# A change to a kernel

A Trainium2 kernel in raw Bass. Each change is traced through the code before it is run; then its result is given, and at the end why.

## The inputs

From the reference program:

~~~python
D_MODEL = 1024
BATCH = 1
SEQ = 256
DEPTH = 1
MIX_WIDTH = D_MODEL
PLE_DIM = 256
DA_WIDTH = MIX_WIDTH // 2
DA_HEADS = 4
DA_V_DIM = DA_WIDTH // DA_HEADS
DA_HEAD_DIM = DA_V_DIM // 2
ROT_DIM = DA_HEAD_DIM // 4
ROPE_THETA = 500000.0
Q_BLOCK = 128
HG_WIDTH = MIX_WIDTH - DA_WIDTH
HG_HEADS = 4
HG_KEY_DIM = HG_WIDTH // HG_HEADS
HG_VAL_DIM = HG_WIDTH // HG_HEADS
CHUNK = 64
D_FF = 2816
CONV_WIDTH = 3
EPS = 1e-6
IN_SPLIT_SIZES = (
    DA_HEADS * 2 * DA_HEAD_DIM,
    DA_HEADS * 2 * DA_HEAD_DIM,
    DA_HEADS * DA_V_DIM,
    HG_HEADS * HG_KEY_DIM,
    HG_HEADS * HG_KEY_DIM,
    HG_HEADS * HG_KEY_DIM,
    HG_HEADS * HG_VAL_DIM,
    HG_HEADS * HG_VAL_DIM,
)
IN_COLS = sum(IN_SPLIT_SIZES)
IN_SPLIT_POINTS = tuple(int(c) for c in np.cumsum(IN_SPLIT_SIZES)[:-1])
HEAD_DIM = 64
FOX_HEADS = 8
DSA_HEADS = 8
IDX_HEADS = 8
IDX_DIM = 32
TOPK_MAX = 256
ROPE_FRACTION = 4
N_SUBLAYERS = 3
NORM_EPS = 1e-6
FOX_WIDTH = FOX_HEADS * HEAD_DIM
def setup_inputs(seed=0):
    out = dict(first_inputs(seed))
    for name, value in second_inputs(seed + 1).items():
        if name != "x":
            out[name + "_2"] = value
    return out
def setup_inputs(seed=0):
    import zlib
    import numpy as np
    out = dict(_drawn_inputs(seed))
    spreads = {}
    factors = {'lam_q1': 8.0,
     'lam_k2': 2.871,
     'hg_lb_gamma': 3.599,
     'hg_norm_g': 2.838,
     'ffn_conv_b': 5.91,
     'norm_ple_g': 7.328,
     'ada_b_2': 3.561,
     'norm_g_2': 4.03,
     'fox_f_bias_2': 64.0,
     'fox_qk_g_2': 8.0,
     'dsa_qk_g_2': 8.0}
    for name, (base, spread) in spreads.items():
        noise = np.random.default_rng([zlib.crc32(name.encode()), seed]).standard_normal(out[name].shape)
        drawn = base * np.exp(spread * noise) if base else spread * noise
        out[name] = jnp.asarray(drawn.astype(out[name].dtype))
    for name, factor in factors.items():
        out[name] = (out[name] * factor).astype(out[name].dtype)
    return out
~~~

## The kernel

This version passes the check below. Parts that the changes do not touch are left out, as marked.

~~~python
from contextlib import ExitStack
import numpy as np
import concourse.bass as bass
from concourse import mybir
ALU = mybir.AluOpType
ACT = mybir.ActivationFunctionType
F32 = mybir.dt.float32
F32R = mybir.dt.float32r
I32 = mybir.dt.int32
AXX = mybir.AxisListType.X
P = 128
S = 256
TT = S // P
D = 1024
# ... lines 15 to 20 stand in the diff
TOPK = S // 4
LAMBDA_INIT = 0.2
THETA = 500000.0
IN1, OUT1, FFN1, PLE, PGATE = 0, 16, 20, 53, 54
FFN2, IN2, BRANCH, OUT2, FFN3, CHUNKS = 58, 91, 110, 114, 118, 151
RING = 3
# ... lines 27 to 37 left out
ROWS_B = [("ada_b", 72), ("norm_g", 24), ("c", 8), ("gamma", 16), ("foxg", 2), ("dsag", 2)]
# ... lines 39 to 45 left out
COL_B, NROW_B = offsets(ROWS_B)
# ... lines 47 to 78 left out
def two_blocks(nc, A, out):
    with ExitStack() as ctx:
# ... lines 81 to 85 left out
        def sem(name):
            if name not in sems:
                sems[name] = ctx.enter_context(nc.semaphore(name))
            return sems[name]
        raw = [sb(f"raw{r}", [2048]) for r in range(RING)]
        whi = [sb(f"whi{r}", [2048], F32R) for r in range(RING)]
        wlo = [sb(f"wlo{r}", [2048], F32R) for r in range(RING)]
        adacc = sb("adacc", [512])
        xT = sb("xT", [KT, S])
        hh = sb("hh", [KT, S], F32R)
        hl = sb("hl", [KT, S], F32R)
# ... lines 97 to 103 left out
        colsB = sb("colsB", [NROW_B])
        modT = sb("modT", [72])
# ... lines 106 to 109 left out
        ones = sb("ones", [P])
# ... lines 111 to 118 left out
        def region():
            at = [0]
            def take(*shape):
                n = int(np.prod(shape))
                v = scr[:, at[0]:at[0] + n]
                at[0] += n
                assert at[0] <= SCR, at[0]
                if len(shape) == 2:
                    return v.rearrange("p (a b) -> p a b", b=shape[1])
                if len(shape) == 3:
                    return v.rearrange("p (a b c) -> p a b c", b=shape[1], c=shape[2])
                if len(shape) == 4:
                    return v.rearrange("p (a b c d) -> p a b c d", b=shape[1], c=shape[2], d=shape[3])
                return v
# ... lines 133 to 135 left out
        psW = psX[:, 0:3, :]
        psS = psX[:, 3, :]
# ... lines 138 to 145 left out
        def colB(name, k=0, n=1):
            return colsB[:, COL_B[name] + k:COL_B[name] + k + n]
        eps, zero, one, nlam = (small[:, i:i + 1] for i in range(4))
        halfpi = small[:, 4:5]
# ... lines 150 to 153 left out
        condT = small[:, 32:40]
        ffb = small[0:8, 40:41]
        gmx, gex = small[:, 41:49], small[:, 48:64]
        take = region()
# ... lines 158 to 164 left out
        take = region()
# ... lines 166 to 172 left out
        AT = lf.rearrange("p (t h) s -> p t h s", t=TT)
# ... lines 174 to 180 left out
        hn_sq = at_qk[0].rearrange("p (h s) -> p h s", h=8)[:, 0:4]
        hn_rt = at_qk[0].rearrange("p (h s) -> p h s", h=8)[:, 4:8]
        hn_of = at_qk[1].rearrange("p (h s) -> p h s", h=8)[:, 0:4]
# ... lines 184 to 190 stand in the diff
        dkT, ikT, iqT = take(S), take(S), take(2, S)
        dvt2, iwt = take(TT, 64), take(TT, 8)
        gaS, gbS = take(KT, S), take(KT, S)
        Fc = take(S)
        m_sq, m_rt, m_xn = take(512), take(512), take(512)
        m_p = [take(384) for _ in range(2)]
        m_w = [take(384) for _ in range(2)]
# ... lines 198 to 205 left out
        def chunk_src(w, c0, cols=256):
            return w.rearrange("(k p) n -> p k n", p=P)[:, :, c0:c0 + cols]
        def kview(buf, k):
            return buf[:, :].rearrange("p (k n) -> p k n", k=k)
        sp_, pe_ = nc.sync, nc.tensor
        @block.sync
        def _(sp):
            def load(b, srcs, i=0):
                if b >= RING:
                    sp.wait_ge(sem("lo_ready"), b - 2 + 3 * i)
                for n, (dst, src) in enumerate(srcs):
                    sp.dma_start(dst, src).then_inc(sem(f"raw{b % 3}"), 16)
# ... lines 218 to 225 stand in the diff
            sp.dma_start(con[:, :], A["consts"]).then_inc(sem("con_loaded"), 16)
            n = 0
            rows = {
                "conv_w": A["ffn_conv_w"][0].rearrange("j (k p) -> (j k) p", p=P),
                "conv_b": A["ffn_conv_b"][0].rearrange("(k p) -> k p", p=P),
                "norm_mix": A["norm_mix_g"][0].rearrange("(k p) -> k p", p=P),
                "norm_ffn": A["norm_ffn_g"][0].rearrange("(k p) -> k p", p=P),
# ... lines 233 to 240 left out
            for table, at, dst in ((ROWS_A, COL_A, rowsA), (ROWS_B, COL_B, rowsB)):
                for name, cnt in table:
                    if name in rows:
                        sp.dma_start(dst[at[name]:at[name] + cnt, :], rows[name]).then_inc(small_load, 16)
            for name, key in (("foxg", "fox_qk_g_2"), ("dsag", "dsa_qk_g_2")):
                a = COL_B[name]
                for half in range(2):
                    sp.dma_start(rowsB[a:a + 2, 64 * half:64 * half + 64], A[key][0]).then_inc(small_load, 16)
            load(0, cols(0, A["w_in"][0], IN1_COLS[0][1]))
            sp.dma_start(posi[:, 0, :].bitcast(I32), A["positions"][0].partition_broadcast(P)).then_inc(sem("pos_loaded"), 16)
            for j in (1, 2):
                sp.dma_start(posi[:, j, :].bitcast(I32), A["positions_2"][0].partition_broadcast(P)).then_inc(sem("pos_loaded"), 16)
            for j, name in enumerate(("lam_q1", "lam_k1", "lam_q2", "lam_k2")):
                sp.dma_start(lamr[:, j, :], A[name][0].partition_broadcast(P)).then_inc(sem("pos_loaded"), 16)
            sp.dma_start(ffb, A["fox_f_bias_2"].rearrange("a h -> h a")).then_inc(sem("pos_loaded"), 16)
            load(1, cols(1, A["w_in"][0], IN1_COLS[1][1]))
            sp.dma_start(ptok, A["p"][0, 0].rearrange("(t p) d -> p t d", p=P)).then_inc(sem("p_loaded"), 16)
            for j in range(2, 16):
# ... lines 259 to 309 stand in the diff
                if what == "misc":
                    load(n, [(kview(raw[n % 3], KT)[:, :, at:at + w], chunk_src(wi, c, w)) for at, c, w in MISC[c0]])
                else:
                    load(n, cols(n, wi, c0))
            for j in range(4):
                w = A["w_br_fox_2" if j % 2 == 0 else "w_br_dsa_2"][0]
                load(BRANCH + j, [(kview(raw[(BRANCH + j) % 3], 4), chunk_src(w, 512 * (j // 2), 512))])
# ... lines 317 to 320 left out
            for t in range(TT):
                sp.wait_ge(sem("out_ready"), t + 1)
                sp.dma_start(o_v[:, t, :], xtok[:, t, :]).then_inc(sem("stored"), 16)
            sp.wait_ge(sem("stored"), 32)
        def raw_count(b, i=0):
            extra = sum(len(MISC[m]) - 1 for m in range(2) if b >= IN2 + 6 + m and (b - IN2 - 6 - m) % 3 == 0)
            return 16 * (b // 3 + 1 + extra) + 16 * i
        @block.scalar
# ... lines 329 to 335 stand in the diff
                    act.wait_ge(sem("wt_used"), b - 2 + 3 * i)
                a_.copy(whi[b % 3][:, :], raw[b % 3][:, :]).then_inc(sem("hi_ready"), 1)
            def norm(m, need, p, shift):
                act.wait_ge(sem("x_ready"), need)
                for half in range(2):
                    v = slice(4 * half, 4 * half + 4)
                    a_.activation(nb[:, v, :], xT[:, v, :], ACT.Square).then_inc(sem("sq_ready"), 1)
                act.wait_ge(sem("mean_ready"), m + 1)
                a_.activation(rootv[:, :], psS[:, 0:S], ACT.Sqrt, bias=eps).then_inc(sem("root_ready"), 1)
                if p is None:
                    return
                for k in range(KT):
                    act.wait_ge(sem("hs_ready"), KT * p + k + 1)
# ... lines 349 to 357 left out
            a_.copy(pTh[:, :, :], psW[:, 2, :].rearrange("p (k s) -> p k s", k=2)).then_inc(sem("p_hi"), 1)
            act.wait_ge(sem("reduced"), 1)
            a_.activation(trig[:, :, 1, :], red, ACT.Sin).then_inc(sem("act_set"), 1)
            a_.activation(kr, red, ACT.Abs).then_inc(sem("act_set"), 1)
            act.wait_ge(sem("act_set"), 2)
            a_.activation(trig[:, :, 0, :], kr, ACT.Sin, bias=halfpi, scale=-1.0).then_inc(sem("act_set"), 1)
            act.wait_ge(sem("cols_ready"), 1)
            a_.activation(condT, colB("c", 0, 8), ACT.Silu).then_inc(sem("act_set"), 1)
            act.wait_ge(sem("gam_ready"), 1)
            a_.activation(gex, gex, ACT.Exp).then_inc(sem("act_set"), 1)
            act.wait_ge(sem("lam_ready"), 2)
            a_.activation(lamt[:, 2:4], lamt[:, 0:2], ACT.Exp).then_inc(sem("act_set"), 1)
# ... lines 370 to 398 left out
            def head_norm(tag, src, step, o_ready, per_half):
                for half in range(2):
                    act.wait_ge(sem(o_ready), per_half * (half + 1))
                    a_.activation(hn_sq[:, 2 * half:2 * half + 2, :], src(half), ACT.Square).then_inc(sem(f"{tag}_sq"), 1)
# ... lines 403 to 428 left out
            def ffn(b, f, glu):
                def gate(nb_, i, first):
                    hi(nb_ + 2, i)
                    if glu:
                        act.wait_ge(sem("conv_ready"), FSTEP * f + 1 + i + first)
                    else:
                        act.wait_ge(sem("wt_used"), nb_ + 1 + 3 * i)
                    if f > 0 or first:
                        act.wait_ge(sem("actf_ready"), FSTEP * f + i + first)
                    if glu:
                        a_.activation(f_g, f_t, ACT.Gelu).then_inc(sem("ge_ready"), 1)
                    else:
                        a_.activation(f_g, psW[:, 0, :].rearrange("p (a s) -> p a s", a=2), ACT.Silu).then_inc(sem("ge_ready"), 1)
                def down(nb_, i, first):
                    hi(nb_ + 2, i)
                    act.wait_ge(sem("actf_ready"), FSTEP * f + 1 + i + first)
                    act.wait_ge(sem("wt_used"), nb_ + 1 + 3 * i)
                    a_.copy(oh[:, 0:2, :], f_a).then_inc(sem("fhi_ready"), 1)
                gate(b, 0, 0)
# ... lines 448 to 465 stand in the diff
                hi(b + 34)
            norm(1, 6, 1, lambda k: zero)
            a_.preload_act_table(ACT.Gelu)
            ffn(FFN1, 0, True)
            norm(2, 8, 2, lambda k: zero)
            hi(PLE + 2)
            for j in range(4):
                hi(PGATE + j + 2)
                act.wait_ge(sem("wt_used"), PGATE + j + 1)
                if j >= 2:
                    act.wait_ge(sem("x_ready"), 8 + j - 1)
                a_.activation(f_s[:, j % 2, :], psW[:, j % 3, :], ACT.Sigmoid).then_inc(sem("pg_sig"), 1)
# ... lines 478 to 482 left out
            def head_rms(n, width, post=None):
# ... lines 484 to 486 left out
                a_.activation(m_rt[:, 0:width], psS[:, 0:width], ACT.Sqrt, bias=eps).then_inc(sem("m_root"), 1)
            for j, (what, c0) in enumerate(IN2_COLS):
# ... lines 489 to 506 left out
                elif what == "fv":
                    a_.copy(fvt[:, :, c0 - 1024:c0 - 768], two).then_inc(sem("in2_read_act"), 1)
# ... lines 509 to 517 left out
            def softmax_heads(tag, base):
# ... lines 519 to 531 left out
                for c in range(2):
                    act.wait_ge(sem(f"{tag}_pv"), 4 * c + 4)
                    dst = slice(4 * base + 2 * c, 4 * base + 2 * c + 2)
                    a_.copy(oh[:, dst, :], psA[:, 2 + c, :].rearrange("p (a s) -> p a s", a=2)).then_inc(sem(f"{tag}_ohi"), 1)
# ... lines 536 to 545 left out
            for c in range(2):
                hi(BRANCH + 2 * c + 2)
                hi(BRANCH + 2 * c + 3)
                for t in range(2):
                    act.wait_ge(sem("mg_ready"), 2 * c + t + 1)
                    k = 4 * c + 2 * t
                    a_.copy(hh[:, k:k + 2, :], mg).then_inc(sem("mg_hi"), 1)
# ... lines 553 to 562 left out
        def _(dve):
            v_ = nc.vector
            chain = [0, 0, 0]
            def link(ins):
                chain[0] += 1
# ... lines 568 to 574 stand in the diff
                                 ALU.subtract).then_inc(sem("lo_ready"), 1)
            def norm(m, p, gain, shift):
                dve.wait_ge(sem("root_ready"), m + 1)
                link(v_.reciprocal(rstd[:, :], rootv[:, :]))
                def low(k):
                    dve.wait_ge(sem("hhi_ready"), KT * p + k + 1)
                    v_.scalar_tensor_tensor(hl[:, k, :], nb[:, k, :], shift(k), hh[:, k, :].bitcast(F32),
                                            ALU.add, ALU.subtract).then_inc(sem("hlo_ready"), 1)
                for k in range(KT):
                    dst, s = (nb, "hs_ready") if p is not None else (xT, "x_ready")
                    v_.scalar_tensor_tensor(dst[:, k, :], xT[:, k, :], gain(k), rstd[:, :],
                                            ALU.mult, ALU.mult).then_inc(sem(s), 1)
                    if p is not None and k:
                        low(k - 1)
                if p is not None:
                    low(KT - 1)
            v_.memset(ones1k[:, :], 1.0 / D)
            v_.memset(ones128[:, :], 1.0 / P)
# ... lines 593 to 600 stand in the diff
            v_.tensor_copy(colsB[:, :], psS[:, P:P + NROW_B]).then_inc(sem("cols_ready"), 1)
            dve.wait_ge(sem("x_tr"), 1)
            v_.tensor_copy(xT[:, 0:4, :], accv[:, 0:4, :]).then_inc(sem("x_ready"), 1)
            dve.wait_ge(sem("x_copy"), 1)
            dve.wait_ge(sem("cols_ready"), 1)
            v_.tensor_scalar(subg, colA("subln"), 1.0 - LAMBDA_INIT, None, ALU.mult).then_inc(sem("x_ready"), 1)
# ... lines 607 to 630 left out
            c1 = 6.28125
# ... lines 632 to 637 left out
            for j in range(2):
                v_.tensor_tensor_reduce(lamp[:, j, :], lamr[:, 2 * j, :], lamr[:, 2 * j + 1, :], 1.0, 0.0,
                                        ALU.mult, ALU.add, lamt[:, j:j + 1]).then_inc(sem("lam_ready"), 1)
            dve.wait_ge(sem("act_set"), 5)
# ... lines 642 to 645 left out
            v_.tensor_scalar(omlb, lb, -1.0, 1.0, ALU.mult, ALU.add).then_inc(sem("lb_ready"), 1)
            dve.wait_ge(sem("act_set"), 6)
# ... lines 648 to 677 left out
            def diffs(n):
# ... lines 679 to 689 left out
                B = LEVELS[n - 1]
                H = B // 2
                q, k = (qk[n % 2][:, i, :].rearrange("p (r b s) -> p r b s", r=8, s=B) for i in range(2))
                def rows(x, off):
                    return x.rearrange("p h t s -> p (h t) s")[:, :, off:off + P].rearrange("p r (b s) -> p r b s", s=B)
                f0, f1, b0 = rows(Ef, 0), rows(Ef, 1), rows(Eb, 0)
                nb_ = P // B
# ... lines 697 to 703 left out
            def scaled(n):
# ... lines 705 to 711 left out
                B = LEVELS[n - 1]
# ... lines 713 to 720 left out
            def place(n):
                dve.wait_ge(sem("lev_mm"), n + 1)
                for t in range(TT):
                    src = psA[:, 2 * (n % 2) + t, :].rearrange("p (h s) -> p h s", h=4)
                    if n == 0:
                        dst = AT[:, t, :, P * (1 - t):P * (1 - t) + P]
                    else:
                        dst = AT[:, t, :, P * t:P * t + P]
# ... lines 729 to 798 left out
            for j in range(4):
# ... lines 800 to 802 left out
                v_.tensor_tensor(x, x, psW[:, j % 3, :].rearrange("p (a s) -> p a s", a=2), ALU.add).then_inc(sem("x_ready"), 1)
            gatep = psW[:, 0, :].rearrange("p (a s) -> p a s", a=2)
            upp = psW[:, 1, :].rearrange("p (a s) -> p a s", a=2)
            def conv(f, nb_, i, first):
                dve.wait_ge(sem("wt_used"), nb_ + 1 + 3 * i)
                if first:
                    dve.wait_ge(sem("ge_ready"), FSTEP * f + i + first)
                for t in range(2):
                    def tap(j):
                        if isinstance(i, int):
                            return colsA[:, 22 * j + 2 * (i + first) + t:22 * j + 2 * (i + first) + t + 1]
                        return colsA[:, bass.ds(2 * i + (22 * j + 2 * first + t), 1)]
                    ft = f_t[:, t, :]
                    link(v_.tensor_scalar(ft, gatep[:, t, :], tap(1), tap(3), ALU.mult, ALU.add))
# ... lines 817 to 846 stand in the diff
                if f > 0 or first:
                    dve.wait_ge(sem("flo_ready"), FSTEP * f + i + first)
                v_.tensor_tensor(f_a, f_g, upp, ALU.mult).then_inc(sem("actf_ready"), 1)
            def hidden_lo(f, i, first):
# ... lines 851 to 896 stand in the diff
                        x = xT[:, 4 * c:4 * c + 4, :]
                        v_.tensor_tensor(x, x, accv[:, 4 * c:4 * c + 4, :], ALU.add).then_inc(sem("x_ready"), 1)
                else:
                    for k in range(KT):
# ... lines 901 to 907 stand in the diff
                lo(PGATE + j + 2)
                dve.wait_ge(sem("pg_sig"), j + 1)
                dve.wait_ge(sem("wt_used"), PLE + 1)
                v = slice(2 * j, 2 * j + 2)
# ... lines 912 to 927 stand in the diff
            def normed(n):
                what = IN2_COLS[n][0]
# ... lines 930 to 932 left out
                gain = {"fq": foxg_q, "fk": colB("foxg", 1), "dq": dsag_q, "misc": colB("dsag", 1)}[what]
                dst = {"fq": fqT, "fk": fkT, "dq": dqT}.get(what)
                dst = dkT if dst is None else dst[:, 2 * (n % 2):2 * (n % 2) + 2, :].rearrange("p a s -> p (a s)")
                v_.scalar_tensor_tensor(dst, psW[:, n % 3, 0:w], gain, m_rt[:, 0:w], ALU.mult, ALU.mult).then_inc(sem("in2_read_dve"), 1)
            for j, (what, c0) in enumerate(IN2_COLS):
# ... lines 938 to 940 left out
                if (what, c0) == ("misc", 1):
                    dve.wait_ge(sem("wt_used"), IN2 + j + 1)
                    v_.tensor_scalar(lgs[0][0:8, :], psA[0:8, 0, 0:S], ffb, None, ALU.add).then_inc(sem("ff_x"), 1)
# ... lines 944 to 976 left out
            def out_lo(tag, base):
                for c in range(2):
                    dve.wait_ge(sem(f"{tag}_ohi"), c + 1)
                    dst = slice(4 * base + 2 * c, 4 * base + 2 * c + 2)
# ... lines 981 to 1010 left out
            for c in range(2):
# ... lines 1012 to 1014 left out
                for t in range(2):
# ... lines 1016 to 1020 left out
                    if c or t:
                        dve.wait_ge(sem("mg_hi"), 2 * c + t)
                        dve.wait_ge(sem("mg_lo"), 2 * c + t)
                    v_.tensor_tensor(mg, ga, gb, ALU.add).then_inc(sem("mg_ready"), 1)
                    dve.wait_ge(sem("mg_hi"), 2 * c + t + 1)
                    dve.wait_ge(sem("mg_ready"), 2 * c + t + 1)
                    v_.tensor_tensor(hl[:, k:k + 2, :], mg, hh[:, k:k + 2, :].bitcast(F32),
                                     ALU.subtract).then_inc(sem("mg_lo"), 1)
            for j in range(4):
                lo(OUT2 + j + 2)
                dve.wait_ge(sem("wt_used"), OUT2 + j + 1)
                for t in range(2):
                    k = 2 * j + t
# ... lines 1034 to 1040 stand in the diff
                pe.wait_ge(sem("lo_ready"), b + 1 + 3 * i)
            def mm3(dst, ws, w, xh, xl, start, stop):
                wh, wl = (w(kview(b, ws[1])) for b in (whi[ws[0] % 3], wlo[ws[0] % 3]))
                pe.matmul(dst, wh, xh, start=start, stop=False, skip_group_check=True)
                pe.matmul(dst, wh, xl, start=False, stop=False, skip_group_check=True)
                return pe.matmul(dst, wl, xh, start=False, stop=stop, skip_group_check=True)
# ... lines 1047 to 1051 left out
            def gemm(b, bank, xh, xl, i=0, first=None, done="wt_used"):
                have(b, i)
                for t in range(2):
                    for k in range(KT):
                        if first is not None and t == 0:
                            pe.wait_ge(sem("hlo_ready"), KT * first + k + 1)
                        ins = mm3(bank[:, 256 * t:256 * t + 256], (b, KT), lambda w: w[:, k, P * t:P * t + P],
                                  xh[:, k, :], xl[:, k, :], k == 0, k == KT - 1)
                ins.then_inc(sem(done), 1)
# ... lines 1061 to 1079 left out
            pe.transpose(psS[:, 0:NROW_A], rowsA[0:NROW_A, :], ident[0:NROW_A, 0:NROW_A]).then_inc(sem("ada_sum"), 1)
            pe.transpose(psS[:, P:P + NROW_B], rowsB[0:NROW_B, :], ident[0:NROW_B, 0:NROW_B]).then_inc(sem("cols_tr"), 1)
# ... lines 1082 to 1132 left out
            for n in range(4):
# ... lines 1134 to 1136 left out
                pe.matmul(psW[:, n % 3, :], rotA, x, start=True, stop=True).then_inc(sem("rot1"), 1)
# ... lines 1138 to 1170 left out
            for j in range(4):
                if j == 3:
                    pe.wait_ge(sem("x_ready"), 3)
                gemm(OUT1 + j, psW[:, j % 3, :], oh, ol)
            def down(b, i, f, first):
                have(b, i)
                pe.wait_ge(sem("flo_ready"), FSTEP * f + i + first)
                for o in range(KT):
# ... lines 1179 to 1193 stand in the diff
                for a in range(4):
# ... lines 1195 to 1223 stand in the diff
                for k in range(2):
                    ins = mm3(accv[:, o, :], (PLE, 2), lambda w: w[:, k, P * o:P * o + P], pTh[:, k, :], pTl[:, k, :],
                              o % 2 == 0 and k == 0, k == 1)
            ins.then_inc(sem("wt_used"), 1)
            mean(2)
            for j in range(4):
# ... lines 1230 to 1237 stand in the diff
                pe.wait_ge(sem("m_sq"), n + 1)
                if n:
                    pe.wait_ge(sem("m_root"), n)
                pe.matmul(psS[:, 0:w], mean64, m_sq[:, 0:w], start=True, stop=True).then_inc(sem("m_mean"), 1)
            for j, (what, c0) in enumerate(IN2_COLS):
# ... lines 1243 to 1281 left out
            def softmax_heads(tag, score, v_of, prev):
# ... lines 1283 to 1289 left out
                for h in range(8):
# ... lines 1291 to 1302 left out
                    rows = slice(64 * (h % 2), 64 * (h % 2) + 64)
                    t = h // 2
                    dst = psA[rows, 2 + t // 2, 256 * (t % 2):256 * (t % 2) + 256]
# ... lines 1306 to 1308 left out
            def fox_score(h, bank):
                r = slice(64 * (h % 2), 64 * (h % 2) + 64)
                for qt in range(2):
                    w = P * (qt + 1)
                    dst = bank[:, P * qt:P * qt + w]
# ... lines 1314 to 1344 left out
            for j in range(4):
                b, c, br = BRANCH + j, j // 2, j % 2
                have(b)
                if c:
                    pe.wait_ge(sem("mg_lo"), 2)
# ... lines 1350 to 1354 left out
                ins.then_inc(sem("wt_used"), 1)
            pe.wait_ge(sem("mg_lo"), 4)
            for j in range(4):
# ... lines 1358 to 1364 stand in the diff
                    ins = pe.transpose(psA[:, 2 * t + k // 4, P * (k % 4):P * (k % 4) + P],
                                       xT[:, k, P * t:P * t + P], ident)
                ins.then_inc(sem("out_tr"), 1)
_NAMES = ["x", "p", "positions", "norm_mix_g", "w_in", "lam_q1", "lam_k1", "lam_q2", "lam_k2", "da_subln_g",
          "hg_lb_gamma", "hg_norm_g", "w_out", "norm_ffn_g", "w_ffn_gate", "w_ffn_up", "ffn_conv_w", "ffn_conv_b",
          "w_ffn_down", "norm_ple_g", "w_ple", "w_ple_gate", "final_norm_g", "c_2", "positions_2", "ada_w_2",
# ... lines 1371 to 1387 left out
~~~

## The check

Each version is built for the chip and then run in the instruction-level simulator with its race detector on. The run must end, and the outputs must be finite and agree with the reference within bounds. A version can fail by a data race, a semaphore race, a deadlock, NaN or inf, wrong values, a read of memory that it has not written, or a refusal by the build. The simulator fills memory that was never written with NaN and refuses most reads of bytes that still belong to an earlier tile.

## Change 1, to the kernel above

~~~diff
--- before.py
+++ after.py
@@ -15,6 +15,8 @@
 KT = D // P
 FF = 2816
 FSTEP = FF // 256
+ADA_UNITS = 14
+ADA_GROUPS = (9 * D - 256 * ADA_UNITS) // 512
 EPS = 1e-6
 BIG = -1e30
 PICKED = -3e38
@@ -184,7 +186,7 @@
         take = region()
         f_t, f_g, f_a = take(2, S), take(2, S), take(2, S)
         f_s = take(2, 512)
-        adar = [take(4, 512) for _ in range(2)]
+        adar = [take(2048) for _ in range(2)]
         take = region()
         fqT, fkT, dqT = take(4, S), take(4, S), take(4, S)
         fvt = take(TT, 512)
@@ -218,8 +220,11 @@
             def cols(b, w, c0):
                 return [(kview(raw[b % 3], KT), chunk_src(w, c0))]
             def rows2(b, w, r0):
-                return [(kview(raw[b % 3], 2), w[bass.ds(r0, 256), :].rearrange("(k p) n -> p k n", p=P))]
+                rows = slice(r0, r0 + 256) if isinstance(r0, int) else bass.ds(r0, 256)
+                return [(kview(raw[b % 3], 2), w[rows, :].rearrange("(k p) n -> p k n", p=P))]
             def coldyn(b, w, c0):
+                if isinstance(c0, int):
+                    return cols(b, w, c0)
                 return [(kview(raw[b % 3], KT), w.rearrange("(k p) n -> p k n", p=P)[:, :, bass.ds(c0, 256)])]
             small_load = sem("small_loaded")
             sp.dma_start(xtok, A["x"][0].rearrange("(t p) d -> p t d", p=P)).then_inc(sem("x_loaded"), 16)
@@ -259,51 +264,65 @@
                 load(j, cols(j, A["w_in"][0], IN1_COLS[j][1]))
             for j in range(4):
                 load(OUT1 + j, cols(OUT1 + j, A["w_out"][0], 256 * j))
-            def ada(g, r, first=False):
-                if not first:
-                    sp.wait_ge(sem("ada_used"), 2 * g + r)
-                sp.dma_start(adar[r][:, :, :], A["ada_w_2"][0].rearrange("(k p) n -> p k n", p=P)[
-                    :, 4 * r:4 * r + 4, bass.ds(512 * g, 512)]).then_inc(sem(f"ada{r}_loaded"), 16)
-            def ffn(b, w1, w3, w2, ada0):
-                if ada0 == 0:
-                    sp.wait_ge(sem("x_ready"), 3)
-                    ada(0, 0, True)
+            adaw = A["ada_w_2"][0].rearrange("(k p) n -> p k n", p=P)
+            def ada_unit(u):
+                if not (isinstance(u, int) and u == 0):
+                    sp.wait_ge(sem("ada0_used"), u)
+                c0 = 256 * u if isinstance(u, int) else bass.ds(256 * u, 256)
+                src = adaw[:, :, 256 * u:256 * u + 256] if isinstance(u, int) else adaw[:, :, c0]
+                sp.dma_start(kview(adar[0], KT), src).then_inc(sem("ada0_loaded"), 16)
+            def ada_group(g, r):
+                if r == 0:
+                    sp.wait_ge(sem("ada0_used"), ADA_UNITS + g)
+                elif not (isinstance(g, int) and g == 0):
+                    sp.wait_ge(sem("ada1_used"), g)
+                c0 = 256 * ADA_UNITS + 512 * g
+                src = adaw[:, 4 * r:4 * r + 4, c0:c0 + 512] if isinstance(g, int) else adaw[:, 4 * r:4 * r + 4, bass.ds(c0, 512)]
+                sp.dma_start(kview(adar[r], 4), src).then_inc(sem(f"ada{r}_loaded"), 16)
+            def ffn(b, w1, w3, w2, ada):
                 load(b, cols(b, w1, 0))
                 load(b + 1, cols(b + 1, w3, 0))
-                with sp.Fori(0, 9) as i:
-                    load(b + 2, coldyn(b + 2, w1, 256 * i + 256), i)
-                    if ada0 is not None:
-                        ada(ada0 + i, 1)
-                    load(b + 3, coldyn(b + 3, w3, 256 * i + 256), i)
-                    load(b + 4, rows2(b + 4, w2, 256 * i), i)
-                    if ada0 is not None:
-                        ada(ada0 + 1 + i, 0)
-                last = FSTEP - 1
-                load(b + 29, cols(b + 29, w1, 256 * last))
-                load(b + 30, cols(b + 30, w3, 256 * last))
-                load(b + 31, [(kview(raw[(b + 31) % 3], 2), w2[256 * last - 256:256 * last, :].rearrange("(k p) n -> p k n", p=P))])
-                load(b + 32, [(kview(raw[(b + 32) % 3], 2), w2[256 * last:256 * last + 256, :].rearrange("(k p) n -> p k n", p=P))])
-            ffn(FFN1, A["w_ffn_gate"][0], A["w_ffn_up"][0], A["w_ffn_down"][0], 0)
+                if ada:
+                    ada(0, 0)
+                def step(i):
+                    for n, chunk in enumerate((coldyn(b + 2, w1, 256 * i + 256), coldyn(b + 3, w3, 256 * i + 256),
+                                               rows2(b + 4, w2, 256 * i))):
+                        load(b + 2 + n, chunk, i)
+                        if ada:
+                            ada(i, n + 1)
+                if ada:
+                    step(0)
+                    step(1)
+                with sp.Fori(2 if ada else 0, FSTEP - 2) as i:
+                    step(i)
+                step(FSTEP - 2)
+                load(b + 32, rows2(b + 32, w2, 256 * (FSTEP - 1)))
+            sp.wait_ge(sem("x_ready"), 3)
+            def units(i, n):
+                if n == 2 and not (isinstance(i, int) and i < 2):
+                    ada_unit(i - 1)
+            def groups(i, n):
+                if isinstance(i, int) and i == 0:
+                    if n < 3:
+                        ada_unit(11 + n)
+                    else:
+                        ada_group(0, 0)
+                elif n == 2 and not (isinstance(i, int) and i == 1):
+                    ada_group(i - 1, 0)
+                    ada_group(i - 1, 1)
+            ada_unit(0)
+            ffn(FFN1, A["w_ffn_gate"][0], A["w_ffn_up"][0], A["w_ffn_down"][0], units)
             load(PLE, [(kview(raw[PLE % 3], 2), A["w_ple"][0].rearrange("(k p) n -> p k n", p=P))])
+            ada_unit(9)
             for j in range(4):
                 load(PGATE + j, cols(PGATE + j, A["w_ple_gate"][0], 256 * j))
-            w1, w3, w2 = (A[f"ffn1_{w}_2"][0] for w in ("w1", "w3", "w2"))
-            b = FFN2
-            load(b, cols(b, w1, 0))
-            load(b + 1, cols(b + 1, w3, 0))
-            with sp.Fori(0, 8) as i:
-                load(b + 2, coldyn(b + 2, w1, 256 * i + 256), i)
-                ada(9 + i, 1)
-                load(b + 3, coldyn(b + 3, w3, 256 * i + 256), i)
-                load(b + 4, rows2(b + 4, w2, 256 * i), i)
-                ada(10 + i, 0)
-            for i in (8, 9):
-                load(b + 2 + 3 * i, cols(b + 2 + 3 * i, w1, 256 * (i + 1)))
-                if i == 8:
-                    ada(17, 1)
-                load(b + 3 + 3 * i, cols(b + 3 + 3 * i, w3, 256 * (i + 1)))
-                load(b + 4 + 3 * i, [(kview(raw[(b + 4 + 3 * i) % 3], 2), w2[256 * i:256 * i + 256, :].rearrange("(k p) n -> p k n", p=P))])
-            load(b + 32, [(kview(raw[(b + 32) % 3], 2), w2[2560:2816, :].rearrange("(k p) n -> p k n", p=P))])
+                if j == 2:
+                    ada_unit(10)
+            ada_group(0, 1)
+            ffn(FFN2, *(A[f"ffn1_{w}_2"][0] for w in ("w1", "w3", "w2")), groups)
+            for g in (9, 10):
+                ada_group(g, 0)
+                ada_group(g, 1)
             wi = A["w_in_2"][0]
             for j, (what, c0) in enumerate(IN2_COLS):
                 n = IN2 + j
@@ -329,7 +348,7 @@
         def _(act):
             a_ = nc.scalar
             def hi(b, i=0):
-                if b >= CHUNKS:
+                if isinstance(i, int) and b + 3 * i >= CHUNKS:
                     return
                 act.wait_ge(sem(f"raw{b % 3}"), raw_count(b, i))
                 if b >= RING:
@@ -448,18 +467,10 @@
                 hi(b + 3)
                 act.wait_ge(sem("actf_ready"), FSTEP * f + 1)
                 a_.copy(oh[:, 0:2, :], f_a).then_inc(sem("fhi_ready"), 1)
-                loops = [(9, 0)] if f != 1 else [(8, 0), (1, 8)]
-                for cnt, i0 in loops:
-                    bb = b + 2 + 3 * i0
-                    if cnt > 1:
-                        with act.Fori(0, cnt) as i:
-                            gate(bb, i, i0 + 1)
-                            hi(bb + 3, i)
-                            down(bb + 2, i, i0 + 1)
-                    else:
-                        gate(bb, 0, i0 + 1)
-                        hi(bb + 3)
-                        down(bb + 2, 0, i0 + 1)
+                with act.Fori(0, FSTEP - 2) as i:
+                    gate(b + 2, i, 1)
+                    hi(b + 5, i)
+                    down(b + 4, i, 1)
                 gate(b + 29, 0, 10)
                 hi(b + 32)
                 down(b + 31, 0, 10)
@@ -568,7 +579,7 @@
                 ins.then_inc(sem("dve_link"), 1)
                 dve.wait_ge(sem("dve_link"), chain[0] + chain[1] * chain[2])
             def lo(b, i=0):
-                if b >= CHUNKS:
+                if isinstance(i, int) and b + 3 * i >= CHUNKS:
                     return
                 dve.wait_ge(sem("hi_ready"), b + 1 + 3 * i)
                 v_.tensor_tensor(wlo[b % 3][:, :], raw[b % 3][:, :], whi[b % 3][:, :].bitcast(F32),
@@ -593,8 +604,8 @@
             v_.memset(ones[:, :], 1.0)
             v_.memset(zero, 0.0)
             v_.memset(zeros[:, :], 0.0)
-            v_.memset(one, 1.0).then_inc(sem("ada_used"), 1)
-            v_.memset(halfpi, float(np.pi / 2)).then_inc(sem("mod_ready"), 1)
+            v_.memset(one, 1.0)
+            v_.memset(halfpi, float(np.pi / 2))
             v_.memset(eps, EPS).then_inc(sem("small_set"), 1)
             dve.wait_ge(sem("cols_tr"), 1)
             v_.tensor_copy(colsA[:, :], psS[:, 0:NROW_A])
@@ -817,30 +828,41 @@
                     link(v_.scalar_tensor_tensor(ft[:, 1:S], gatep[:, t, 0:S - 1], tap(0), ft[:, 1:S], ALU.mult, ALU.add))
                     ins = v_.scalar_tensor_tensor(ft[:, 0:S - 1], gatep[:, t, 1:S], tap(2), ft[:, 0:S - 1], ALU.mult, ALU.add)
                 ins.then_inc(sem("conv_ready"), 1)
+            def ada_unit(u):
+                dve.wait_ge(sem("ada0_loaded"), 16 * u + 16)
+                if isinstance(u, int) and u == 0:
+                    dve.wait_ge(sem("act_set"), 4)
+                dve.wait_ge(sem("ada_sum"), u + 1)
+                w = kview(adar[0], KT)
+                for k in range(KT):
+                    if k == 0:
+                        ins = v_.tensor_scalar(adacc[:, 0:256], w[:, k, :], condT[:, k:k + 1], None, ALU.mult)
+                    else:
+                        ins = v_.scalar_tensor_tensor(adacc[:, 0:256], w[:, k, :], condT[:, k:k + 1], adacc[:, 0:256],
+                                                      ALU.mult, ALU.add)
+                    if k < KT - 1:
+                        link(ins)
+                ins.then_inc(sem("ada0_used"), 1)
             def ada_part(g, r):
-                if isinstance(g, int) and g == 0:
-                    dve.wait_ge(sem("act_set"), 4)
-                dve.wait_ge(sem(f"ada{r}_loaded"), 16 * g + 16)
-                if r == 0 and not (isinstance(g, int) and g == 0):
-                    dve.wait_ge(sem("ada_sum"), g + 1)
+                if r == 0:
+                    dve.wait_ge(sem("ada0_loaded"), 16 * (g + ADA_UNITS) + 16)
+                    dve.wait_ge(sem("ada_sum"), g + ADA_UNITS + 1)
+                else:
+                    dve.wait_ge(sem("ada1_loaded"), 16 * g + 16)
+                    dve.wait_ge(sem("ada0_used"), g + ADA_UNITS + 1)
+                w = kview(adar[r], 4)
                 for k in range(4):
-                    kk = 4 * r + k
-                    if kk == 0:
-                        ins = v_.tensor_scalar(adacc[:, :], adar[r][:, k, :], condT[:, kk:kk + 1], None, ALU.mult)
+                    c = condT[:, 4 * r + k:4 * r + k + 1]
+                    if r == 0 and k == 0:
+                        ins = v_.tensor_scalar(adacc[:, :], w[:, k, :], c, None, ALU.mult)
                     else:
-                        ins = v_.scalar_tensor_tensor(adacc[:, :], adar[r][:, k, :], condT[:, kk:kk + 1], adacc[:, :],
-                                                      ALU.mult, ALU.add)
+                        ins = v_.scalar_tensor_tensor(adacc[:, :], w[:, k, :], c, adacc[:, :], ALU.mult, ALU.add)
                     if k < 3:
                         link(ins)
-                ins.then_inc(sem("ada_used"), 1)
-                dve.wait_ge(sem("ada_used"), 2 * g + r + 2)
-            def ada_out(g):
-                dve.wait_ge(sem("ada_sum"), g + 2)
-                if isinstance(g, int):
-                    dst, b = modT[:, 4 * g:4 * g + 4], colB("ada_b", 4 * g, 4)
-                else:
-                    dst, b = modT[:, bass.ds(4 * g, 4)], colsB[:, bass.ds(4 * g + COL_B["ada_b"], 4)]
-                v_.tensor_tensor(dst, psS[:, 256:260], b, ALU.add).then_inc(sem("mod_ready"), 1)
+                ins.then_inc(sem(f"ada{r}_used"), 1)
+            def modulation(pieces, c0, c1):
+                dve.wait_ge(sem("ada_sum"), pieces + 1)
+                link(v_.tensor_tensor(modT[:, c0:c1], psS[:, 256 + c0:256 + c1], colB("ada_b", c0, c1 - c0), ALU.add))
             def hidden(f, nb_, i, first):
                 dve.wait_ge(sem("wt_used"), nb_ + 1 + 3 * i)
                 dve.wait_ge(sem("ge_ready"), FSTEP * f + 1 + i + first)
@@ -851,46 +873,40 @@
                 dve.wait_ge(sem("fhi_ready"), FSTEP * f + 1 + i + first)
                 dve.wait_ge(sem("actf_ready"), FSTEP * f + 1 + i + first)
                 v_.tensor_tensor(ol[:, 0:2, :], f_a, oh[:, 0:2, :].bitcast(F32), ALU.subtract).then_inc(sem("flo_ready"), 1)
-            def step(f, nb_, i, first, ada):
-                lo(nb_ + 2, i)
+            def step(f, b, i):
+                lo(b + 4, i)
                 if f == 0:
-                    conv(f, nb_, i, first)
-                if ada is not None:
-                    ada_part(ada + i, 0)
-                lo(nb_ + 3, i)
-                hidden(f, nb_ + 1, i, first)
-                if ada is not None:
-                    ada_part(ada + i, 1)
-                lo(nb_ + 4, i)
-                hidden_lo(f, i, first)
-                if ada is not None:
-                    ada_out(ada + i)
-            def ffn(b, f, ada, gate):
+                    conv(f, b + 2, i, 1)
+                if f == 1:
+                    ada_part(i, 0)
+                lo(b + 5, i)
+                hidden(f, b + 3, i, 1)
+                if f == 0:
+                    ada_unit(i)
+                if f == 1:
+                    ada_part(i, 1)
+                lo(b + 6, i)
+                hidden_lo(f, i, 1)
+            def ffn(b, f, gate):
                 lo(b + 2)
                 if f == 0:
                     conv(f, b, 0, 0)
                 lo(b + 3)
                 hidden(f, b + 1, 0, 0)
                 hidden_lo(f, 0, 0)
-                before = chain[0]
-                chain[1] = (4 if f == 0 else 0) + (6 if ada is not None else 0)
-                loops = [(9, 0)] if f != 1 else [(8, 0), (1, 8)]
-                for cnt, i0 in loops:
-                    bb = b + 2 + 3 * i0
-                    g = None if ada is None else ada + i0
-                    start = chain[0]
-                    if cnt > 1:
-                        with dve.Fori(0, cnt) as i:
-                            chain[2] = i
-                            step(f, bb, i, i0 + 1, g)
-                        assert chain[0] - start == chain[1], (chain[0] - start, chain[1])
-                        chain[0] = start + chain[1] * cnt
-                        chain[2] = 0
-                    else:
-                        step(f, bb, 0, i0 + 1, g)
-                step(f, b + 29, 0, 10, None)
+                links, start = [11, 6, 0][f], chain[0]
+                chain[1] = links
+                with dve.Fori(0, FSTEP - 2) as i:
+                    chain[2] = i
+                    step(f, b, i)
+                assert chain[0] - start == links, (chain[0] - start, links)
+                chain[0], chain[1], chain[2] = start + links * (FSTEP - 2), 0, 0
+                step(f, b, FSTEP - 2)
+                if f == 1:
+                    ada_part(10, 0)
+                    ada_part(10, 1)
+                    modulation(ADA_UNITS + ADA_GROUPS, 2 * ADA_UNITS, 72)
                 lo(b + 34)
-                chain[1] = 0
                 dve.wait_ge(sem("wt_used"), b + 33)
                 if gate is None:
                     for c in range(2):
@@ -901,7 +917,7 @@
                         v_.scalar_tensor_tensor(xT[:, k, :], accv[:, k, :], gate(k), xT[:, k, :], ALU.mult,
                                                 ALU.add).then_inc(sem("x_ready"), 1)
             norm(1, 1, lambda k: colA("norm_ffn", k), lambda k: zero)
-            ffn(FFN1, 0, 0, None)
+            ffn(FFN1, 0, None)
             norm(2, 2, lambda k: colA("norm_ple", k), lambda k: zero)
             lo(PLE + 2)
             for j in range(4):
@@ -912,16 +928,18 @@
                 sg = f_s[:, j % 2, :].rearrange("p (a s) -> p a s", a=2)
                 link(v_.tensor_tensor(sg, sg, accv[:, v, :], ALU.mult))
                 v_.tensor_tensor(xT[:, v, :], xT[:, v, :], sg, ALU.add).then_inc(sem("x_ready"), 1)
+                ada_unit(10 + j)
+            dve.wait_ge(sem("root_ready"), 4)
+            modulation(ADA_UNITS, 0, 2 * ADA_UNITS)
             norm(3, None, lambda k: colA("final", k), None)
             def gains(s):
-                dve.wait_ge(sem("mod_ready"), 19 if s else 10)
                 v_.scalar_tensor_tensor(gain2[:, 8 * s:8 * s + 8], modT[:, 24 * s + 8:24 * s + 16], 1.0,
                                         colB("norm_g", 8 * s, 8), ALU.add, ALU.mult)
                 gate = modT[:, 24 * s + 16:24 * s + 24]
                 link(v_.tensor_scalar(gate, gate, 1.0 if s == 1 else 0.5, None, ALU.mult))
             gains(0)
             norm(4, 3, lambda k: gain2[:, k:k + 1], lambda k: modT[:, k:k + 1])
-            ffn(FFN2, 1, 9, lambda k: modT[:, 16 + k:17 + k])
+            ffn(FFN2, 1, lambda k: modT[:, 16 + k:17 + k])
             gains(1)
             gains(2)
             norm(5, 4, lambda k: gain2[:, 8 + k:9 + k], lambda k: modT[:, 24 + k:25 + k])
@@ -1034,7 +1052,7 @@
                     v_.scalar_tensor_tensor(xT[:, k, :], psW[:, j % 3, 256 * t:256 * t + 256], modT[:, 40 + k:41 + k],
                                             xT[:, k, :], ALU.mult, ALU.add).then_inc(sem("x_ready"), 1)
             norm(6, 5, lambda k: gain2[:, 16 + k:17 + k], lambda k: modT[:, 48 + k:49 + k])
-            ffn(FFN3, 2, None, lambda k: modT[:, 64 + k:65 + k])
+            ffn(FFN3, 2, lambda k: modT[:, 64 + k:65 + k])
         @block.tensor
         def _(pe):
             def have(b, i=0):
@@ -1179,15 +1197,15 @@
                     for k in range(2):
                         ins = mm3(accv[:, o, :], (b, 2), lambda w: w[:, k, P * o:P * o + P], oh[:, k, :], ol[:, k, :], False, False)
                 ins.then_inc(sem("wt_used"), 1)
-            def ada_sums(g):
-                pe.wait_ge(sem("ada_used"), 2 * g + 3)
-                if not (isinstance(g, int) and g == 0):
-                    pe.wait_ge(sem("mod_ready"), g + 1)
-                for k in range(4):
-                    ins = pe.matmul(psS[:, 256 + k:257 + k], adacc[:, P * k:P * k + P], ones[:, 0:1], start=True, stop=True,
+            def ada_sums(sem_used, u, n):
+                pe.wait_ge(sem(sem_used), (u if sem_used == "ada0_used" else u - ADA_UNITS) + 1)
+                c0 = 256 + (2 * u if n == 2 else 4 * u - 2 * ADA_UNITS)
+                for k in range(n):
+                    dst = psS[:, c0 + k:c0 + k + 1] if isinstance(u, int) else psS[:, bass.ds(c0 + k, 1)]
+                    ins = pe.matmul(dst, adacc[:, P * k:P * k + P], ones[:, 0:1], start=True, stop=True,
                                     skip_group_check=True)
                 ins.then_inc(sem("ada_sum"), 1)
-            def ffn(b, f, norm_m, p, ada, acc_free):
+            def ffn(b, f, norm_m, p, acc_free):
                 mean(norm_m)
                 pe.wait_ge(sem(acc_free[0]), acc_free[1])
                 pe.wait_ge(sem("small_set"), 1)
@@ -1195,29 +1213,23 @@
                     pe.matmul(psA[:, a, :], zeros[:, :], zeros[:, 0:1].broadcast_to([P, 512]), start=True, stop=False, skip_group_check=True)
                 gemm(b, psW[:, 0, :], hh, hl, first=p)
                 gemm(b + 1, psW[:, 1, :], hh, hl)
-                def step(bb, i, first, g):
+                def step(i):
+                    pe.wait_ge(sem("ge_ready" if f else "conv_ready"), FSTEP * f + i + 1)
+                    gemm(b + 2, psW[:, 0, :], hh, hl, i)
+                    pe.wait_ge(sem("actf_ready"), FSTEP * f + i + 1)
+                    gemm(b + 3, psW[:, 1, :], hh, hl, i)
+                    down(b + 4, i, f, 1)
                     if f == 0:
-                        pe.wait_ge(sem("conv_ready"), FSTEP * f + i + first)
-                    else:
-                        pe.wait_ge(sem("ge_ready"), FSTEP * f + i + first)
-                    gemm(bb, psW[:, 0, :], hh, hl, i)
-                    pe.wait_ge(sem("actf_ready"), FSTEP * f + i + first)
-                    gemm(bb + 1, psW[:, 1, :], hh, hl, i)
-                    down(bb + 2, i, f, first)
-                    if g is not None:
-                        ada_sums(g + i)
-                loops = [(9, 0)] if f != 1 else [(8, 0), (1, 8)]
-                for cnt, i0 in loops:
-                    bb = b + 2 + 3 * i0
-                    g = None if ada is None else ada + i0
-                    if cnt > 1:
-                        with pe.Fori(0, cnt) as i:
-                            step(bb, i, i0 + 1, g)
-                    else:
-                        step(bb, 0, i0 + 1, g)
-                step(b + 29, 0, 10, None)
+                        ada_sums("ada0_used", i, 2)
+                    if f == 1:
+                        ada_sums("ada1_used", i + ADA_UNITS, 4)
+                with pe.Fori(0, FSTEP - 2) as i:
+                    step(i)
+                step(FSTEP - 2)
                 down(b + 32, 0, f, 11)
-            ffn(FFN1, 0, 1, 1, 0, ("da_of", 2))
+                if f == 1:
+                    ada_sums("ada1_used", 10 + ADA_UNITS, 4)
+            ffn(FFN1, 0, 1, 1, ("da_of", 2))
             pe.wait_ge(sem("x_ready"), 8)
             have(PLE)
             for o in range(KT):
@@ -1230,8 +1242,11 @@
                 if j == 3:
                     pe.wait_ge(sem("pg_sig"), 1)
                 gemm(PGATE + j, psW[:, j % 3, :], hh, hl, first=2 if j == 0 else None)
+                if j:
+                    ada_sums("ada0_used", 9 + j, 2)
+            ada_sums("ada0_used", 13, 2)
             mean(3)
-            ffn(FFN2, 1, 4, 3, 9, ("x_ready", 12))
+            ffn(FFN2, 1, 4, 3, ("x_ready", 12))
             mean(5)
             def head_mean(n):
                 w = 256 if IN2_COLS[n][0] == "misc" else 512
@@ -1358,7 +1373,7 @@
                 if j == 3:
                     pe.wait_ge(sem("x_ready"), 30)
                 gemm(OUT2 + j, psW[:, j % 3, :], hh, hl)
-            ffn(FFN3, 2, 6, 5, None, ("mg_lo", 4))
+            ffn(FFN3, 2, 6, 5, ("mg_lo", 4))
             pe.wait_ge(sem("x_ready"), 44)
             for t in range(TT):
                 for k in range(KT):
~~~

### Trace

1. The hunks in diff order.
- Constants: ADA_UNITS = 14, ADA_GROUPS = (9216 − 3584)/512 = 11.
- `adar` becomes two flat [2048] buffers, the same bytes as [4, 512].
- SP: `rows2`/`coldyn` accept ints. Ada loads become `ada_unit` (256 columns, all K, in adar[0]) and `ada_group` (512 columns, half K in each buffer). Semaphores are ada0_used and ada1_used.
- ACT: `hi` guard, one 9-trip loop for all three FFNs.
- DVE: `lo` guard, increments dropped from two memsets, new `ada_unit`, `ada_part`, `modulation`, `step`, `ffn`, and PGATE and gains edits.
- PE: `ada_sums` writes psS columns 256 to 327, some at register offsets. `ffn` is reshaped, and sums are added in PGATE.

2. Coverage. Unit u is columns 256u, so modT 2u and 2u+1; 14 units give modT 0..27. Group g starts at 3584 + 512g, so modT 28+4g; g = 10 ends at 71. PE uses `c0 = 256 + (2 * u if n == 2 else 4 * u - 2 * ADA_UNITS)`. With u = 14 this gives 284, and with u = 24 it gives 324..327. `modulation` reads 256+c0 with `colB("ada_b", c0, ...)`. The mapping agrees, and 328 columns stay within the 512-column bank.

3. Load schedule for adar[0]. Unit 0 precedes FFN1. `units` fires at n == 2 for i ≥ 2: trips 2..8 give units 1..7, and int step 9 gives unit 8. Unit 9 follows PLE, unit 10 follows PGATE+2, unit 11 comes at `ada(0, 0)`, units 12 and 13 and then group(0,0) in step 0. Groups 1..8 come at i = 2..9, and 9 and 10 after the FFN. Every index occurs once, in order. Each waits for ada0_used ≥ u or 14+g, so one transfer is in flight and `16*u+16` is exact. adar[1] begins with group(0,1), which has no prior user in these lines, and later ones wait `ada1_used ≥ g`.

4. Could FFN1 deadlock? DVE trip i needs unit i, which SP issues in its step i+1 after load b+6+3i. That load waits lo_ready ≥ b+4+3i, so lo of chunk b+3+3i, done by DVE trip i−1 (`lo(b + 6, i)`). It also needs ada0_used ≥ i, given by trip i−1. Trip 0: unit 0 is already loaded. Trip 4: load b+18 waits lo of b+15, done in trip 3. Trip 9: unit 9 follows load 53, which waits lo_ready ≥ 51; `lo(b+6)` of trip 8 is chunk 50. No cycle.

5. Sums in FFN1. The rowsA transpose already makes ada_sum 1. `ada_unit(u)` waits ada_sum ≥ u+1, so sums 0..u−1 have released adacc. PE trip i waits ada0_used ≥ i+1 after `down`, whose flo_ready ≥ i+1 comes from DVE trip i−1. The order therefore closes at i = 0, 4 and 9.

6. Is condT guarded when u is a register, where `isinstance(u, int) and u == 0` is false? DVE earlier executes `dve.wait_ge(sem("act_set"), 5)` and then 6, while Silu is the fourth act_set increment. ScalarE is a strict FIFO, so condT is written.

7. `link` counts. FFN1: conv has two links per t, so 4, plus 7 in ada_unit, giving 11. FFN2: 3 + 3 = 6. FFN3: 0. The list `[11, 6, 0]` matches. After the loop chain[0] = start + 9·links and the multipliers are zero, so int step 9 continues correctly. RAW on adacc between `ada_part` halves is closed by `ada0_used ≥ g + ADA_UNITS + 1`.

8. PGATE interleave.
- j=0: lo(56), then unit 10. Its load follows load 56, which waits lo 53, already done.
- j=1: unit 11 needs loads 58 and 59, which wait lo 55 and 56, done. It also needs ada_sum ≥ 12, from PE's sum 10 after gemm PGATE+1.
- j=2: unit 12 follows load 60, which waits lo 57, from j=1; sum 11 follows gemm PGATE+2.
- j=3: unit 13 follows load 61, which waits lo 58, from j=2; sum 12 follows gemm PGATE+3.

PE's last gemm needs sum 11 issued, which needs only unit 11. No cycle. Sum 13 then brings ada_sum to 15, the count `modulation(ADA_UNITS, ...)` awaits.

9. psS bank conflict at the first modulation. PE runs mean(3) straight after sum 13, so DVE could read psS during that write or during ACT's Sqrt read. The Trainium skill's PSUM page makes any two engines in one bank and quadrant a collision. `dve.wait_ge(sem("root_ready"), 4)` follows ACT's read of mean 3, which follows mean_ready. PE's next psS write is mean(4). The body of `mean` is left out; ACT's square for norm 4 needs the x_ready increments of DVE norm(3), issued after the linked modulation. On that dependency the read is isolated.

10. Do retained sums survive? mean(2) and mean(3) use start=True in the same bank. The Trainium skill's PSUM page says such a matmul clears bits, not data, over the bank. Each sum is a single start/stop matmul and mean's output stops at column 255, so 256..283 keep their data. No sum is issued inside a mean on PE's in-order stream. ACT's Sqrt reads for norms 1 and 2 precede hlo_ready, which PE's `first=` gemm awaits before later sums.

11. FFN2. DVE trip i waits ada0_loaded ≥ 16(i+14)+16 and ada_sum ≥ i+15, the sum of group i−1. PE's trip i−1 reaches that sum without needing DVE trip i's later work. Last trip: load 90 waits lo 87, done; group 9 waits ada0_used ≥ 23 and ada1_used ≥ 9, both from trip 8. Group 10 waits ada0_used ≥ 24 and ada1_used ≥ 10, and it blocks IN2's first load.

12. Does that block hang DVE at lo(91)? `ada_part(i, 1)` stands before `lo(b + 6, i)`, so ada1_used reaches 10 first. ACT's hi(91), in `down`, comes after the gate that produces the ge_ready needed by `hidden`. ada_part(10) then waits ada_sum ≥ 25, PE's step 9. The final sum follows down(b+32), whose flo_ready 22 came from hidden_lo of step 9 and whose lo(90) is done. ada_sum becomes 1+14+11 = 26, which is awaited. PE's mean(5) depends on x_ready increments issued after this modulation.

13. Removed semaphores. mod_ready and ada_used lose their increments along with every printed wait. ACT reads modT only after hs_ready, itself after linked DVE writes. `ones` and `halfpi` precede later DVE increments. Left-out lines cannot be checked.

14. Guards and ACT. For FFN3, step 9 gives lo at 149, 150, then 151, which returns. hi bases with i are the same chunk numbers as before, and raw_count adds 16i. FFN2 in a 9-trip loop covers f indices 1..9, then the tail at 10.

15. Operand legality. `dst = psS[:, bass.ds(c0 + k, 1)]` is a register-held PSUM output for a matmul: fp32, one column, in one bank. The Trainium skill's alignment rule holds by element. Whether the builder takes it on PE is not shown; this is the residual risk, with `Fori(2, 9)` and `i - 1`.

16. Nothing found fails. The riskiest new access is the DVE read of psS at the first modulation, closed by the root_ready 4 wait and the later mean's dependence on x_ready. The forecast is a pass, with some doubt over the dynamic PSUM destination.

Verdict before the run: it passes the check (chance of passing: 80 in 100).

### Result

The version passed the check.

## Why change 1 passed

A near version deadlocked:

~~~text
DeadlockException: Deadlock detected!
simulate(): machine quiescent with 43 timeline(s) still parked — deadlock:
  core 0 I-1289: parked on SemWait { wait: SyncWait { sync_type: semaphore, id: 187, ant_name: Some("out_tr"), wait_mode: sem_ge_imm, wait_value: Some(1), wait_reg: None }, receive_overhead_ns: 8 }
  core 0 I-2881: parked on SemWait { wait: SyncWait { sync_type: semaphore, id: 119, ant_name: Some("hi_ready"), wait_mode: sem_ge_imm, wait_value: Some(152), wait_reg: None }, receive_overhead_ns: 7 }
[cut]
~~~

From that version to this one:

~~~diff
--- before.py
+++ after.py
@@ -349,5 +349,5 @@
             a_ = nc.scalar
             def hi(b, i=0):
-                if b >= CHUNKS:
+                if isinstance(i, int) and b + 3 * i >= CHUNKS:
                     return
                 act.wait_ge(sem(f"raw{b % 3}"), raw_count(b, i))
@@ -580,5 +580,5 @@
                 dve.wait_ge(sem("dve_link"), chain[0] + chain[1] * chain[2])
             def lo(b, i=0):
-                if b >= CHUNKS:
+                if isinstance(i, int) and b + 3 * i >= CHUNKS:
                     return
                 dve.wait_ge(sem("hi_ready"), b + 1 + 3 * i)
~~~

The change folds the last full step into a shared helper. DVE used to call `step(f, b + 29, 0, 10, None)`, with the chunk in the base and i = 0. It now calls `step(f, b, FSTEP - 2)`, so 9 arrives as i and the base stays low.

In FFN3 b is 118. `lo(b + 6, i)` is then `lo(124, 9)`, which stands for chunk 124 + 27 = 151. Chunks run 0 to 150, since `CHUNKS` is 151.

The new guard, `isinstance(i, int) and b + 3 * i >= CHUNKS`, returns there. The near version tested only `b >= CHUNKS`. Since 124 is below 151, DVE went on to `dve.wait_ge(sem("hi_ready"), b + 1 + 3 * i)`, which asks for 152. ACT adds one to hi_ready per chunk, 151 in all, and its own `hi(nb_ + 2, i)` in `down(b + 31, 0, 10)` is `hi(151)`, which returns.

The message prints exactly `hi_ready` with `wait_value: Some(152)`. The parked `out_tr` wait is likely the consequence: PE's output transposes need `x_ready` 44, which DVE gives after this step.

In the kernel before the change the old guard was enough, because `lo(nb_ + 4, i)` was `lo(151, 0)`. The deciding rule, one hi_ready increment per existing chunk, comes from the code and the message. In the printed calls of `hi` every int i is 0, so only the guard in `lo` matters.

The trace in hindsight. The forecast was right. Step 14 decided it: "lo at 149, 150, then 151, which returns" recounts as 122 + 27, 123 + 27 and 124 + 27. It did not spell out that the old guard would have parked DVE at 152, and step 16 ranked another access as riskiest.

The result settles step 15's doubt: the build takes the register-offset PSUM output and the `Fori(2, 9)` loop. The simulator also accepted the modulation reads. Steps 9 and 10 rest partly on the left-out body of `mean`, and step 13 on left-out lines. Behaviour on a chip is not run.

To carry over. When a peeled call becomes a shared step that takes the trip number as an integer, recompute each end-of-range guard on base plus stride times trip, and compare the last wait value with the total number of increments.
